# A change to a kernel

A Trainium2 kernel in raw Bass. Each change is traced through the code before it is run; then its result is given, and at the end why.

## The inputs

From the reference program:

~~~python
D_MODEL = 1024
BATCH = 1
SEQ = 1024
DEPTH = 2
GRID_W = 64
CTX_LEN = 256
HEAD_DIM = 64
ROPE_THETA = 10000.0
EPS = 1e-6
ATTN_SCALE = HEAD_DIM ** -0.5
Q_BLOCK = 128
ATT_WIDTH = D_MODEL // 2
ATT_HEADS = ATT_WIDTH // HEAD_DIM
ATT_KV_HEADS = ATT_HEADS // 4
ATT_GROUP = ATT_HEADS // ATT_KV_HEADS
ATT_KV_WIDTH = ATT_KV_HEADS * HEAD_DIM
POOL_WINDOWS = (2, 4, 8, 16)
POOL_WIDTH = D_MODEL // 4
POOL_GROUP_DIM = POOL_WIDTH // len(POOL_WINDOWS)
NA_WIDTH = D_MODEL // 4
NA_HEADS = NA_WIDTH // HEAD_DIM
NA_KH_MAX = 8
NA_KW = 16
MIX_WIDTH = ATT_WIDTH + POOL_WIDTH + NA_WIDTH
IN_SPLITS = (ATT_WIDTH, ATT_KV_WIDTH, ATT_KV_WIDTH, ATT_WIDTH,
             POOL_WIDTH, POOL_WIDTH,
             NA_WIDTH, NA_WIDTH, NA_WIDTH, NA_WIDTH)
IN_OFFSETS = tuple(int(o) for o in np.cumsum((0,) + IN_SPLITS))
IN_WIDTH = IN_OFFSETS[-1]
SPLIT_POINTS = IN_OFFSETS[1:-1]
DEPTH_2 = 1
CHUNK = 64
PLE_DIM = 256
FOX_HEADS = 8
FOX_HEAD_DIM = 64
RWKV_HEADS = 8
DECAY_LORA = 64
def setup_inputs(seed=0):
    out = dict(first_inputs(seed))
    for name, value in second_inputs(seed + 1).items():
        if name != "x":
            out[name + "_2"] = value
    return out
def setup_inputs(seed=0):
    import zlib
    import numpy as np
    out = dict(_drawn_inputs(seed))
    spreads = {}
    factors = {'att_q_gain': 8.0,
     'att_k_gain': 8.0,
     'pool_scale': 3.705,
     'na_q_gain': 8.0,
     'na_k_gain': 8.0,
     'na_rpb': 8.0,
     'k_k_2': 3.84,
     'gn_g_2': 4.255,
     'gn_b_2': 22.029,
     'g_ple_2': 200.0,
     'g_ffn_2': 3.304,
     'conv_b_2': 3.218,
     'p_2': 8.0,
     'w_ple_gate_2': 8.0,
     'w_ple_up_2': 8.0}
    for name, (base, spread) in spreads.items():
        noise = np.random.default_rng([zlib.crc32(name.encode()), seed]).standard_normal(out[name].shape)
        drawn = base * np.exp(spread * noise) if base else spread * noise
        out[name] = __import__('jax').numpy.asarray(drawn.astype(out[name].dtype))
    for name, factor in factors.items():
        out[name] = (out[name] * factor).astype(out[name].dtype)
    return out
~~~

## The kernel

This version passes the check below. Parts that the changes do not touch are left out, as marked.

~~~python
from contextlib import ExitStack
import concourse.bass as bass
import numpy as np
from concourse import mybir
ACT = mybir.ActivationFunctionType
ALU = mybir.AluOpType
AX_X = mybir.AxisListType.X
F32 = mybir.dt.float32
F32R = mybir.dt.float32r
P = 128
D = 1024
KD = D // P
SEQ = 1024
CTX = 256
TOK = SEQ + CTX
HD = 64
GRID_W = 64
ROWS = SEQ // GRID_W
DEPTH = 2
BANK = 512
# ... lines 21 to 28 left out
CHUNK = 64
D_FF = 2816
FF_TILES = D_FF // P
FOX_TILES = 4
C_LOW = 32
R_TILES = 4
R_ALL = 3 * R_TILES + 2
R_HEADS = 2 * R_TILES
N_CHUNKS = SEQ // CHUNK
# ... lines 38 to 77 left out
    for part in (0, C_LOW):
# ... lines 79 to 94 left out
class Counter:
    def __init__(self, eng, sem):
        self.eng, self.sem, self.n = eng, sem, 0
# ... lines 98 to 101 left out
class Program:
    def __init__(self, nc, ins, out, stack):
        self.nc, self.ins, self.out, self.stack = nc, ins, out, stack
        self.acc = stack.enter_context(nc.psum_tensor("acc", [P, 2, 3 * BANK], F32))
        self.aux = stack.enter_context(nc.psum_tensor("aux", [P, 2, BANK], F32))
        self.names = 0
        self.semaphores = []
    def sbuf(self, st, name, shape, dtype=F32, side="left"):
        self.names += 1
        return st.enter_context(self.nc.sbuf_tensor(f"{name}_{self.names}", shape, dtype, side=side))
    def alike(self, st, name, shape):
        with ExitStack() as before:
            plain = self.sbuf(before, name + "_plain", shape)
        return plain, self.sbuf(st, name, shape, F32R)
    def pair(self, st, name, shape, side="left"):
        return (self.sbuf(st, name + "_hi", shape, F32R, side), self.sbuf(st, name + "_lo", shape, F32R, side))
    def sem(self, name):
        self.names += 1
        self.semaphores.append(self.nc.alloc_semaphore(f"{name}_{self.names}"))
        return self.semaphores[-1]
# ... lines 122 to 126 left out
    for _ in range(times):
        pg.nc.tensor.matmul(bank[:, 0:P], pg.dense[:], pg.dense[:], start=True, stop=True)
def weight_tiles(w, col0=0):
    return lambda t: w[bass.ds(t + col0 // P, 1)].rearrange("t p k n -> p (t k) n")
def load(pg, pairs):
    loaded = pg.sem("operands_loaded")
# ... lines 133 to 138 left out
def full(ap):
    return ap.bitcast(F32)
class Weights:
    def __init__(self, pg, st, nk, ahead=None):
        self.ahead = ahead is not None
        if ahead:
            self.raw, self.hi, self.lo = ahead.raw, ahead.hi, ahead.lo
        else:
            self.raw = pg.sbuf(st, "weights", [P, 2, nk, P])
            self.hi, self.lo = pg.pair(st, "weights", [P, 2, nk, P])
        self.ones = pg.ones[:].to_broadcast([P, nk * P]).rearrange("p (k n) -> p k n", n=P)
        self.loaded = [pg.sem("weights_loaded") for _ in range(2)]
        self.rounded, self.parted = pg.sem("weights_rounded"), pg.sem("weights_parted")
        self.first_rounded = pg.sem("first_weights_rounded")
# ... lines 153 to 161 stand in the diff
        self.hi, self.lo = pg.pair(st, "weights", [P, 2, nk, P], side)
    def begin(self):
        self.loaded = [self.pg.sem("ahead_loaded") for _ in range(2)]
        self.rounded, self.parted = self.pg.sem("ahead_rounded"), self.pg.sem("ahead_parted")
        self.extra_loaded = self.pg.sem("ahead_extra")
    def fetch(self, queue):
        for b in range(2):
            queue.dma_start(self.raw[:, b], self.tiles(b)).then_inc(self.loaded[b], 16)
        for dst, src in self.extra:
            queue.dma_start(dst, src).then_inc(self.extra_loaded, 16)
        if self.extra:
            queue.wait_ge(self.extra_loaded, 16 * len(self.extra))
    def high(self, act, b):
        act.wait_ge(self.loaded[b], 16)
        self.pg.nc.scalar.copy(self.hi[:, b], self.raw[:, b]).then_inc(self.rounded, 1)
# ... lines 177 to 182 stand in the diff
        sp.sem_inc(w.loaded[1], 16)
    else:
# ... lines 185 to 195 left out
def part_first(nc, dve, w):
    if w.ahead:
        dve.sem_inc(w.half_parted, 1)
        dve.sem_inc(w.parted, 4)
        return
    dve.sem_inc(w.parted, 2)
    pieces = [(0, slice(0, w.half), w.half_loaded, w.half_parted), (0, slice(w.half, None), w.loaded[0], w.parted),
              (1, slice(0, None), w.loaded[1], w.parted)]
    for j, (b, ks, loaded, parted) in enumerate(pieces):
# ... lines 205 to 234 left out
def multiply(pg, pe, w, rhs, acc, chunks, nk, acc_ready, acc_free, n, turns=1, maker=None, beside=None):
    nc = pg.nc
    def product(b, c0, cn, kr):
        out, cols, k = acc[:, b, c0:c0 + cn], slice(c0, c0 + cn), kr
        hi, lo = rhs[b] if turns == 2 else rhs
# ... lines 240 to 264 left out
        for c0, cn in chunks:
# ... lines 266 to 297 left out
def gemm_store(pg, w_of, n, rhs, z, chunks, nk=KD, func=None, loads=()):
# ... lines 299 to 302 left out
        acc_ready, acc_free, loaded = pg.sem("acc_ready"), pg.sem("acc_free"), pg.sem("operands_loaded")
# ... lines 304 to 328 left out
def gemm_residual(pg, cn, w_of, n, rhs, x, parts, nk, store=None, squares=None, maker_in=None, beside_in=None, x_source=None, ahead=None, following=None, late=False):
# ... lines 330 to 332 left out
    with ExitStack() as st:
        w = Weights(pg, st, nk, ahead)
        maker = maker_in(st) if maker_in else None
# ... lines 336 to 338 left out
        n_here = n - 1 if late else n
# ... lines 340 to 345 left out
        with nc.Block() as block:
# ... lines 347 to 382 left out
            def _(pool):
# ... lines 384 to 386 left out
                part_weights(nc, pool, w, acc_ready, n)
# ... lines 388 to 394 stand in the diff
                if maker:
# ... lines 396 to 432 left out
            def _(act):
                for t in range(len(x_loaded)):
                    act.dma_start(x[:, t, :], x_source[:, t, :]).then_inc(x_loaded[t], 16)
# ... lines 436 to 438 left out
                for t in range(n_here if store is not None or squares else 0):
                    act.wait_ge(acc_free, t + 3)
                    if store is not None:
                        act.dma_start(store[:, t, :], x[:, t, 0:SEQ]).then_inc(stored, 16)
                    if squares:
# ... lines 444 to 446 left out
                    if beside and t >= 2:
# ... lines 448 to 453 stand in the diff
                if store is not None:
                    act.wait_ge(stored, 16 * n_here)
                if following:
                    act.wait_ge(following.rounded, 2)
class Norm:
    def __init__(self, pg, cn, x, h, gain, u, rstd_all):
        self.pg, self.cn, self.x, self.h, self.gain, self.u, self.rstd_all = pg, cn, x, h, gain, u, rstd_all
        self.spread = pg.sem("x_spread")
        self.kept, self.scaled, self.rounded = pg.sem("x_rstd"), pg.sem("x_scaled"), pg.sem("x_rounded")
        self.even_parted, self.odd_parted = pg.sem("even_parted"), pg.sem("odd_parted")
# ... lines 464 to 467 left out
    def ready(self, pe, k):
        if k % 2:
            pe.wait_ge(self.odd_parted, k // 2 + 1)
# ... lines 471 to 473 left out
        nc, pg = self.pg.nc, self.pg
# ... lines 475 to 480 left out
        nc, pg = self.pg.nc, self.pg
        hi, lo = self.h
# ... lines 483 to 489 left out
        hi, lo = self.h
# ... lines 491 to 495 left out
        hi, lo = self.h
# ... lines 497 to 507 left out
def part_tiles(pg, tiles, dst, loads=()):
    nc = pg.nc
    hi, lo = dst
    rounded, parted = pg.sem("rounded"), pg.sem("parted")
    loaded = pg.sem("operands_loaded")
# ... lines 513 to 530 left out
def head_norm(pg, cn, jobs, width, rope):
    nc, I = pg.nc, pg.ins
# ... lines 533 to 535 left out
    with ExitStack() as st:
# ... lines 537 to 542 left out
        loaded, sq_ready, sq_used = pg.sem("operands_loaded"), pg.sem("squares_ready"), pg.sem("squares_used")
        rms_ready, inverted, spread_ready, normed = pg.sem("rms_ready"), pg.sem("inverted"), pg.sem("spread_ready"), pg.sem("normed")
        rot_ready, rot_used, level_ready, done = pg.sem("rot_ready"), pg.sem("rot_used"), pg.sem("level_ready"), pg.sem("done")
        with nc.Block() as block:
# ... lines 547 to 589 left out
            def _(dve):
                dve.wait_ge(rms_ready, 1)
                nc.vector.reciprocal(rstd[:], rstd[:]).then_inc(inverted, 1)
                def scale(j):
                    z, gain = jobs[j]
# ... lines 595 to 597 left out
                def turn(j):
                    z, gain = jobs[j]
# ... lines 600 to 623 left out
class Pair:
    def __init__(self, q, maxima, blocks, v, k=None, keys=None, bias=None):
        self.q, self.k, self.keys, self.maxima, self.blocks, self.v, self.bias = q, k, keys, maxima, blocks, v, bias
def pair_attention(pg, cn, pairs, q_cols, totals, ring, first_idle, beside=None, mask=None, parts=None):
# ... lines 628 to 632 left out
    for p, pair in enumerate(pairs):
        first_exp.append(len(exps))
        for q0, qn, tiles in pair.blocks:
# ... lines 636 to 649 left out
    for b, (first, last, p, q0, qn) in enumerate(blocks):
        begin = 2 * (last + lag) + 3
# ... lines 652 to 686 left out
    for e, (p, blk, i, t, q0, qn, skip, masked) in enumerate(exps):
        whole = exps[blocks[blk][0] + 1][6] == 0
# ... lines 689 to 699 left out
    with ExitStack() as st:
# ... lines 701 to 714 left out
        out_copied, summed, inverted = pg.sem("out_copied"), pg.sem("summed"), pg.sem("inverted")
        spread, divided = pg.sem("spread"), pg.sem("divided")
        first_copied, part_rounded, parted = pg.sem("first_copied"), pg.sem("part_rounded"), pg.sem("parted")
# ... lines 718 to 734 left out
        with nc.Block() as block:
            @block.tensor
            def _(pe):
# ... lines 738 to 803 left out
                def sums(blk):
# ... lines 805 to 827 left out
            def _(act):
                def prep(p, i):
                    pair, b, cols = pairs[p], p % 2, slice(0, pairs[p].q.shape[-1])
# ... lines 831 to 875 left out
            def _(dve):
                def first_copies():
                    pair, cols, rows = pairs[0], slice(0, pairs[0].q.shape[-1]), halves[1]
# ... lines 879 to 883 left out
                def part_pair(p, hh):
                    pair, b, cols, rows, other = pairs[p], p % 2, slice(0, pairs[p].q.shape[-1]), halves[hh], halves[1 - hh]
# ... lines 886 to 910 left out
                def add(e):
                    dve.wait_ge(exp_done, per_exp * (e + 1))
                    if dve_before[e]:
                        former = max(d for d in dve_adds if d < e)
                        dve.wait_ge(pool_added, pool_before[former + 1])
                    nc.vector.tensor_tensor(beside, probs[:, (e - 1) % ring], probs[:, e % ring], ALU.add).then_inc(dve_added, 1)
# ... lines 917 to 983 left out
    nc, I = pg.nc, pg.ins
# ... lines 985 to 1002 left out
        turned, copied, rounded, rest_cleared = pg.sem("turned"), pg.sem("turn_copied"), pg.sem("keys_rounded"), pg.sem("rest_cleared")
# ... lines 1004 to 1100 left out
def neighbour_attention(pg, cn, units, v_of, pooling_in, ahead):
# ... lines 1102 to 1104 left out
    groups, by_dve, by_act, before = [], [], [], [0]
    for i, (p, qb, pieces, bias, tiles) in enumerate(units):
# ... lines 1107 to 1113 left out
    with ExitStack() as st:
# ... lines 1115 to 1117 left out
        ctx_max, neg_max, sums, inv_sums = (pg.sbuf(st, k, [P, 2, 2]) for k in ("ctx_max", "neg_max", "sums", "inv_sums"))
# ... lines 1119 to 1202 left out
                def copy(t):
                    i, hh, first, m = groups[t]
                    dve.wait_ge(turned, t + 1)
                    if i >= 2:
                        dve.wait_ge(out_ready, i - 1)
                    nc.vector.tensor_copy(probs_t[:, i % 2, hh, first:first + m], banks[t % 3][:, 0:m * P].rearrange("p (a n) -> p a n", n=P)).then_inc(dve_copied, 1)
# ... lines 1209 to 1233 left out
                def copy(t):
                    i, hh, first, m = groups[t]
                    act.wait_ge(turned, t + 1)
                    if i >= 2:
                        act.wait_ge(out_ready, i - 1)
                    nc.scalar.copy(probs_t[:, i % 2, hh, first:first + m], banks[t % 3][:, 0:m * P].rearrange("p (a n) -> p a n", n=P)).then_inc(act_copied, 1)
# ... lines 1240 to 1271 left out
class Modulation:
    def __init__(self, pg, cn, rows, l, mod, given, groups, slots, banks):
        self.pg, self.cn, self.rows, self.l, self.mod, self.groups, self.slots, self.banks = pg, cn, rows, l, mod, groups, slots, banks
        self.act_c, bias, gain, self.gains = given
        self.bias, self.gain = bias[:, l], gain[:, l]
        self.loaded = [pg.sem("weights_loaded") for _ in slots]
        self.acc_ready, self.copied, self.turned, self.added = pg.sem("mod_ready"), pg.sem("row_copied"), pg.sem("rows_turned"), pg.sem("mod_added")
        self.own = pg.sem("gains_made")
    def fetch(self, queue, i):
        n = len(self.slots)
        if i >= n:
            queue.wait_ge(self.acc_ready, i - n + 1)
        first = 4 * self.groups[i]
        tiles = self.pg.ins["w_mod"][self.l, first:first + 4].rearrange("t p k n -> p t k n")
        queue.dma_start(self.slots[i % n], tiles).then_inc(self.loaded[i % n], 16)
# ... lines 1287 to 1302 left out
    def add(self, dve, i):
        dve.wait_ge(self.turned, i + 1)
        first = 4 * self.groups[i]
        turned = self.banks[i % 2][:, P:2 * P].rearrange("p (c r) -> p c r", r=32)[:, :, 0:2]
        self.pg.nc.vector.tensor_tensor(self.mod[:, first:first + 4, :], turned, self.bias[:, first:first + 4].unsqueeze(2).to_broadcast([P, 4, 2]),
                                        ALU.add).then_inc(self.added, 1)
# ... lines 1309 to 1314 left out
def opening(pg, cn, x, scratch, mod, given, cond, weights):
    nc, I = pg.nc, pg.ins
    act_c, bias, gain, gains = given
    total, squares, _, rstd_all = scratch
    raw, w_hi, w_lo = weights
# ... lines 1320 to 1409 left out
class Pooling:
    def __init__(self, pg, st, l, z, out, parts):
        self.pg, self.l, self.z, self.out = pg, l, z, out
        self.parts, first = [], POOL_PAD
        for s0, n in parts:
            self.parts.append((s0, n, first))
            first += n + POOL_PAD
        self.end = first - POOL_PAD
        self.chunks = [(tile, c0, cw) for tile in range(2) for c0, cw in (BOTH if len(parts) == 2 else MAIN)]
        self.inv = pg.sbuf(st, "inv_count", [P, 2, TOK])
        self.wts = pg.sbuf(st, "pool_w", [P, 2, P])
        self.scale = pg.sbuf(st, "pool_scale", [P, 2])
        self.pad = [pg.sbuf(st, "padded", [P, 2, self.end + POOL_PAD]) for _ in range(2)]
        self.loaded, self.own, self.cleared, self.pooled = pg.sem("pool_loaded"), pg.sem("pool_step"), pg.sem("weights_cleared"), pg.sem("pooled")
        self.plan = [("clear", 0, 0), ("clear", 1, 0)]
        for tile in range(2):
            self.plan += [("copy", tile, part) for part in range(len(parts))]
            self.plan += [("level", tile, level) for level in range(2 * tile + 2)]
            self.plan += [("mean", tile, part) for part in range(len(parts))]
            self.plan += [("less", tile, part) for part in range(len(parts))]
    def sync(self, sp):
        I, l = self.pg.ins, self.l
# ... lines 1432 to 1437 left out
    def begin(self, pool):
        self.pg.nc.gpsimd.memset(self.wts[:], 0.0).then_inc(self.cleared, 1)
        self.step = Counter(pool, self.own)
    def advance(self, pool, first, last):
        g, z, step = self.pg.nc.gpsimd, self.z, self.step
        for kind, tile, i in self.plan[first:last]:
# ... lines 1444 to 1459 left out
            else:
# ... lines 1461 to 1465 left out
                else:
                    done = g.tensor_tensor(z[:, tile, s0:s0 + n], mid, z[:, tile, s0:s0 + n], ALU.subtract)
# ... lines 1468 to 1480 left out
    nc, I = pg.nc, pg.ins
    last = l == DEPTH - 1
    narrow = MAIN if last else BOTH
    tiles = [(t, mix[:, t], narrow if t < 4 else BOTH) for t in range(6)]
# ... lines 1485 to 1496 left out
        gain = (0 if j < 4 else 1) if j < 6 else (2 if j < 8 else 3)
# ... lines 1498 to 1529 left out
        raw, w_hi, w_lo = weights
        gains = pg.sbuf(st, "gains", [P, 4])
        ones = pg.ones[:].to_broadcast([P, KD * P]).rearrange("p (k n) -> p k n", n=P)
        hi, lo = h
        stage, _, cos, sin, rstd, turned, level, free = spare
# ... lines 1535 to 1537 left out
        loaded = [pg.sem("weights_loaded") for _ in range(2)]
        rounded, parted, small = pg.sem("weights_rounded"), pg.sem("weights_parted"), pg.sem("operands_loaded")
# ... lines 1540 to 1555 left out
                def fetch(j):
                    sp.dma_start(raw[:, j % 2], I["w_in"][l, tiles[j][0]]).then_inc(loaded[j % 2], 16)
# ... lines 1558 to 1734 left out
    def __init__(self, pg, tiles, dst, gate, gates_dram, loads):
        self.pg, self.tiles, self.h, self.gates_dram, self.loads = pg, tiles, dst, gates_dram, loads
        self.n, self.gate, self.ring = len(tiles), gate, gate.shape[1]
        self.gate_loaded = [pg.sem("gate_loaded") for _ in range(self.ring)]
        self.loaded, self.gated, self.rounded = pg.sem("operands_loaded"), pg.sem("gated"), pg.sem("rounded")
        self.even_parted, self.odd_parted = pg.sem("even_parted"), pg.sem("odd_parted")
# ... lines 1741 to 1762 left out
        hi, lo = self.h
# ... lines 1764 to 1767 left out
        hi, lo = self.h
# ... lines 1769 to 1773 left out
        hi, lo = self.h
# ... lines 1775 to 1781 left out
def first_block(pg, cn, x_dram, arena, square_parts, after):
    nc, I = pg.nc, pg.ins
    gates_dram = nc.dram_tensor("mixer_gates", (P, KD, TOK), F32, kind="Internal").ap()
# ... lines 1785 to 1849 left out
        pair_attention(pg, cn, [query_pair(p) for p in range(4)], SEQ + q_ctx * P, [by_head(5), total[:]], 4, 12 if last else 4, by_head(4))
    pg.end_section()
    ahead = Ahead(pg, early, KD, weight_tiles(pg.ins["w_out"][l]))
# ... lines 1853 to 1877 left out
    nk, n = KD + 2, KD
# ... lines 1879 to 1883 left out
        maker = maker_in([gate[:, 0], gate[:, 1]], rstd_all[:])
# ... lines 1885 to 1981 left out
    hi, lo = merged
    nk = FOX_TILES
# ... lines 1984 to 1989 left out
        summed, rounded, merged_parted = pg.sem("summed"), pg.sem("rounded"), pg.sem("merged_parted")
# ... lines 1991 to 2056 left out
        pair_attention(pg, cn, [forgetting_pair(p) for p in range(FOX_TILES)], SEQ,
                       [k[:, 0, :].rearrange("p (h n) -> p h n", h=2), total[:]], 3, 24, mask=causal[:, 1, :], parts=parts)
def branches(pg, cn, x, x_store, ahead, names, cols, ops, tail, end_decay, minus_c, drams):
    nc, I = pg.nc, pg.ins
# ... lines 2061 to 2117 left out
    part = lambda t, c: ops[:, t, c * BANK:(c + 1) * BANK]
    shift_index = lambda s: s - slot_of(first_shifted, 0)
    extra = [pg.acc[:, b, 2 * BANK:3 * BANK] for b in range(2)]
    with ExitStack() as st:
        hi, lo = pg.pair(st, "h", [P, KD, SEQ])
        raw_w = pg.sbuf(st, "weights", [P, 2, KD, P])
        pairs = [(ahead.hi, ahead.lo), pg.pair(st, "weights", [P, 2, KD, P])]
        w_hi, w_lo = pairs[1]
# ... lines 2126 to 2130 left out
        raw = pg.sbuf(st, "raw", [P, 1 + SEQ])
# ... lines 2132 to 2137 left out
        squares, last_square = tile(0), tile(2)
# ... lines 2139 to 2142 left out
        loaded = [pg.sem("weights_loaded") for _ in range(2)]
        rounded, parted, small = pg.sem("weights_rounded"), pg.sem("weights_parted"), pg.sem("operands_loaded")
# ... lines 2145 to 2161 left out
        logs_ready, summed, sums_turned, c_stored = pg.sem("logs_ready"), pg.sem("summed"), pg.sem("sums_turned"), pg.sem("c_stored")
        minus_kept = pg.sem("minus_kept")
        def product(out, j, k, c):
            b, at = j % 2, slice(c * BANK, (c + 1) * BANK)
            high, low = pairs[j >= 2]
# ... lines 2167 to 2175 left out
        with nc.Block() as block:
            @block.sync
            def _(sp):
                def fetch(j):
                    sp.dma_start(raw_w[:, j % 2], I[kinds[j][1]][kinds[j][2]]).then_inc(loaded[j % 2], 16)
# ... lines 2181 to 2543 left out
def rwkv_scan(pg, cn, z, a_in, b_in, end_decay, tail):
    nc, I = pg.nc, pg.ins
# ... lines 2546 to 2555 left out
    for t0 in range(0, n_tiles + 2, 2):
# ... lines 2557 to 2560 left out
        done, begun = 0, 0
# ... lines 2562 to 2569 left out
    for t, s, _ in order:
# ... lines 2571 to 2581 left out
    with ExitStack() as st:
# ... lines 2583 to 2599 left out
        loaded, made = pg.sem("masks_loaded"), pg.sem("inner_made")
# ... lines 2601 to 2609 left out
        def buffers(t):
            c = t % 2
            return levels_t[:, c], levels[:, c], invs[:, c], invs_t[:, c], gs[:, c], ps[:, c]
        with nc.Block() as block:
# ... lines 2614 to 2617 left out
            def _(pe):
# ... lines 2619 to 2692 left out
                def outer(t, ci, s):
                    n, b, rows = 2 * t + ci, t % 4, halves[ci]
                    pair = lambda ap, p: ap[:, p, n * CHUNK:(n + 1) * CHUNK]
# ... lines 2696 to 2858 left out
def rwkv_finish(pg, cn, z, cols, y, bonus_dram, parts, loads, minus_row, causal, c_parts):
    nc, I = pg.nc, pg.ins
    hi, lo = parts
    per_tile = SEQ // P
    with ExitStack() as st:
# ... lines 2864 to 2869 left out
        beside, c_loaded, rounded = pg.sem("attention_operands_loaded"), pg.sem("c_loaded"), pg.sem("operands_rounded")
        loaded, bonus_loaded, eps_made = pg.sem("operands_loaded"), pg.sem("bonus_loaded"), pg.sem("eps_made")
# ... lines 2872 to 2877 left out
        with nc.Block() as block:
# ... lines 2879 to 2954 left out
            def _(dve):
                tt, stt = nc.vector.tensor_tensor, nc.vector.scalar_tensor_tensor
                nc.vector.memset(eps[:], GN_EPS).then_inc(eps_made, 1)
                def low(p):
                    dve.wait_ge(y_rounded, p + 1)
                    tt(lo[:, p, :], bonus[:, p, :], full(hi[:, p, :]), ALU.subtract).then_inc(y_parted, 1)
# ... lines 2961 to 2964 left out
                tt(c_parts[C_LOW:C_LOW + 2 * FOX_TILES], c_sum, full(c_parts[0:2 * FOX_TILES]), ALU.subtract).then_inc(c_parted, 1)
# ... lines 2966 to 2969 left out
                for p in range(R_TILES):
# ... lines 2971 to 2978 left out
                    if p:
                        low(p - 1)
                low(R_TILES - 1)
                dve.wait_ge(c_parted, 1)
                dve.wait_ge(y_parted, R_TILES)
# ... lines 2984 to 2989 stand in the diff
        self.pg, self.hi, self.lo, self.sums, self.raws, self.first_made, self.n_clear = pg, hi, lo, sums, raws, first_made, n_clear
        self.loaded = [pg.sem("pair_loaded") for _ in raws]
        self.summed, self.rounded, self.parted = pg.sem("weight_sums"), pg.sem("weights_rounded"), pg.sem("weights_parted")
        self.made = pg.sem("products_made")
    def fetch(self, queue, i, tiles):
        n = len(self.raws)
        for dst, tile in zip(self.raws[i % n], tiles):
            queue.dma_start(dst, tile).then_inc(self.loaded[i % n], 16)
# ... lines 2998 to 3006 left out
    def add(self, pool, i):
        tt = self.pg.nc.gpsimd.tensor_tensor
        first, second = self.raws[i % len(self.raws)]
        a11, a12, a21, a22 = first[:, 0:HALF], first[:, HALF:], second[:, 0:HALF], second[:, HALF:]
        s1, s2, s3, s4 = (self.sums[:, s] for s in range(4))
        self.wait_loaded(pool, i)
        if i:
            pool.wait_ge(self.parted, SEVEN * i)
        tt(s1, a21, a22, ALU.add).then_inc(self.summed, 1)
        pool.wait_ge(self.summed, 4 * i + 1)
        tt(s2, s1, a11, ALU.subtract).then_inc(self.summed, 1)
        tt(s3, a11, a21, ALU.subtract).then_inc(self.summed, 1)
        pool.wait_ge(self.summed, 4 * i + 2)
        tt(s4, a12, s2, ALU.subtract).then_inc(self.summed, 1)
    def high(self, act, i, o):
        if i:
            act.wait_ge(self.made, SEVEN * (i - 1) + o + 1)
        elif o >= self.n_clear:
            act.wait_ge(self.first_made, 2)
        if LEFT[o][0] == "S":
            act.wait_ge(self.summed, 4 * i + int(LEFT[o][1]))
        else:
            self.wait_loaded(act, i)
        self.pg.nc.scalar.copy(self.hi[:, o], self.block(i, o)).then_inc(self.rounded, 1)
# ... lines 3031 to 3036 stand in the diff
        self.hi, self.lo, self.whole = operands
        self.spread, self.scaled, self.rounded = pg.sem("x_spread"), pg.sem("x_scaled"), pg.sem("x_rounded")
        self.even_parted, self.odd_parted = pg.sem("even_parted"), pg.sem("odd_parted")
        self.added, self.sum_rounded, self.sum_parted = pg.sem("x_sums"), pg.sem("sums_rounded"), pg.sem("sums_parted")
        self.sums = [RIGHT.index(name) for name in ("T2", "T1", "T3", "T4")]
        self.added_as = {"T1": 1, "T2": 2, "T3": 3, "T4": 4}
# ... lines 3043 to 3051 left out
        nc, pg = self.pg.nc, self.pg
# ... lines 3053 to 3077 left out
        nc, pg = self.pg.nc, self.pg
# ... lines 3079 to 3105 left out
class SevenSums:
    def __init__(self, pg, made, banks, held):
        self.pg, self.made, self.banks = pg, made, banks
        self.first, self.level, self.other = held
        self.first_kept, self.bank_free = pg.sem("first_kept"), pg.sem("bank_free")
# ... lines 3111 to 3120 left out
    def step(self, dve, i, o, dst):
        tt = self.pg.nc.vector.tensor_tensor
        done = (SEVEN - 1) * i + o - 1
        dve.wait_ge(self.made, SEVEN * i + o + 1)
# ... lines 3125 to 3130 left out
        elif o == 3:
            dve.wait_ge(self.bank_free, (SEVEN - 1) * i + 1)
# ... lines 3133 to 3138 left out
            op = tt(dst[1], self.other, bank, ALU.add)
        else:
# ... lines 3141 to 3147 stand in the diff
    jobs = [(p0, n, t) for p0, n in parts for t in range(KD)]
    n_up, tail = FF_TILES, parts[-1][0]
# ... lines 3150 to 3164 stand in the diff
        conv, conv_b = [taps[:, j, :] for j in range(3)], taps[:, 3, :]
        taps_loaded = pg.sem("taps_loaded")
        x_flat = x[:].rearrange("p k n -> p (k n)")
        raws = [(raw_w[:, 0], raw_w[:, 1]), tuple(x[:, k, :].rearrange("p (k n) -> p k n", n=P) for k in (0, 1))]
        raw = [x_flat[:, HALF * SEQ + t * (2 + SEQ):HALF * SEQ + (t + 1) * (2 + SEQ)] for t in range(2)]
        u, u_gate = [more[0][:], x[:, KD - 1, :]], more[1][:]
        kept_sum = x_flat[:, 2 * SEQ:4 * SEQ].rearrange("p (j n) -> p j n", n=BANK)
# ... lines 3172 to 3178 stand in the diff
        ring = [held[:].rearrange("p a n -> p (a n)")[:, 0:SEQ], more[1][:]]
# ... lines 3180 to 3188 stand in the diff
        g_stored, g_loaded = [pg.sem("g_stored") for _ in range(2)], [pg.sem("g_loaded") for _ in range(2)]
        g_rounded, g_parted = pg.sem("g_rounded"), pg.sem("g_parted")
# ... lines 3191 to 3195 left out
        up_tiles = lambda i: [w_up[t] for t in (i, i + FF_TILES)]
        def wait_slot(eng, t):
            if t < n_slots:
                eng.wait_ge(w.made, SEVEN * final + t // 2 + 1)
            else:
                eng.wait_ge(d_made, KD * (1 if t - n_slots < parts[0][1] else 2))
# ... lines 3202 to 3213 stand in the diff
                    sp.wait_ge(gated, i + 1)
                    sp.dma_start(g_dram[:, i, :], u[i % 2]).then_inc(g_stored[i % 2], 16)
                def down_weights(q):
# ... lines 3217 to 3219 left out
                    sp.dma_start(raw_w[:, q % 2, 0:n], w_down[t, :, p0:p0 + n, :]).then_inc(d_loaded[q % 2], 16)
                def fetch_g(t):
# ... lines 3222 to 3224 left out
                    sp.dma_start(stage[t % 2], g_dram[:, t, :]).then_inc(g_loaded[t % 2], 16)
                def fetch_x(k):
                    sp.dma_start(x[:, k, :], x_dram[:, k, :]).then_inc(x_loaded[k], 16)
                for i in range(n_up - 2):
                    if i + 2 < n_pairs:
                        sp.wait_ge(w.parted, SEVEN * (i + 1))
# ... lines 3231 to 3259 left out
            def _(pe):
                def three(out, o, j, start, stop):
                    nc.tensor.matmul(out, w.hi[:, o, j, :], operands[0][:, o, j, :], start=start, stop=False)
                    nc.tensor.matmul(out, w.hi[:, o, j, :], operands[1][:, o, j, :], start=False, stop=False)
# ... lines 3264 to 3270 stand in the diff
                        for c in range(2):
                            out, hi, lo = first_banks[b][c], maker.half(operand_hi, k, c), maker.half(operand_lo, k, c)
                            nc.tensor.matmul(out, f_hi[:, b, k, :], hi, start=(k == 0), stop=False)
                            nc.tensor.matmul(out, f_hi[:, b, k, :], lo, start=False, stop=False)
                            mm = nc.tensor.matmul(out, f_lo[:, b, k, :], hi, start=False, stop=(k == KD - 1))
                        if k == KD - 1:
                            mm.then_inc(first_made, 1)
                for i in range(n_pairs):
                    for o in range(SEVEN):
                        pe.wait_ge(w.parted, SEVEN * i + o + 1)
                        if i:
                            post.wait_bank(pe, i, o)
                        else:
                            if 2 <= o < 6:
                                pe.wait_ge(first_copied, o // 2)
                            if o in maker.sums:
                                pe.wait_ge(maker.sum_parted, maker.sums.index(o) + 1)
# ... lines 3288 to 3292 left out
                for q, (p0, n, t) in enumerate(jobs):
# ... lines 3294 to 3296 left out
                    else:
                        pe.wait_ge(post.first_kept, n_pairs)
                        pe.wait_ge(post.bank_free, (SEVEN - 1) * final + (1, 4)[q])
# ... lines 3300 to 3312 left out
                    mm = nc.tensor.matmul(pg.aux[:, 0, t:t + 1], total[:, t * P:(t + 1) * P], cn["mean"][:, 0:1], start=True, stop=True)
# ... lines 3314 to 3326 stand in the diff
                    pool.wait_ge(d_loaded[b], 16 * (q // 2) + 16)
                    if q < 2:
                        pool.wait_ge(w.made, SEVEN * final + 2 * q + 2)
                    else:
                        pool.wait_ge(d_made, q - 1)
                    nc.gpsimd.tensor_tensor(d_hi[:, b, 0:n], raw_w[:, b, 0:n], ones[:, 0:n], ALU.mult).then_inc(d_rounded, 1)
                    pool.wait_ge(d_rounded, q + 1)
                    nc.gpsimd.tensor_tensor(d_lo[:, b, 0:n], raw_w[:, b, 0:n], full(d_hi[:, b, 0:n]), ALU.subtract).then_inc(d_parted, 1)
            @block.scalar
            def _(act):
# ... lines 3337 to 3340 left out
                def tap(i, t):
# ... lines 3342 to 3346 left out
                    else:
                        act.wait_ge(post.bank_free, (SEVEN - 1) * (i - 1) + (5, 6)[t])
# ... lines 3349 to 3352 left out
                    nc.scalar.activation((u[i % 2], u_gate)[t], raw[t][:, 1:SEQ + 1], ACT.Identity, scale=col(conv[1]), bias=col(conv_b)).then_inc(tapped, 1)
# ... lines 3354 to 3367 stand in the diff
                act.wait_ge(maker.added, 4)
                for b in range(2):
# ... lines 3370 to 3372 left out
                    w.high(act, 0, 3 + b)
# ... lines 3374 to 3402 left out
            def _(dve):
# ... lines 3404 to 3409 stand in the diff
                    dve.wait_ge(g_rounded, t + 1)
                    nc.vector.tensor_tensor(slots[1][:, t % n_slots, :], stage[t % 2], full(slots[0][:, t % n_slots, :]), ALU.subtract).then_inc(g_parted, 1)
# ... lines 3412 to 3429 left out
                for i in range(n_pairs):
# ... lines 3431 to 3435 left out
                    dve.wait_ge(post.bank_free, (SEVEN - 1) * (i + 1))
# ... lines 3437 to 3447 left out
                add_squares(KD - 1)
# ... lines 3449 to 3455 stand in the diff
    qk_dram, v_dram = dram("queries_keys_spill", (P, 2 * FOX_TILES, SEQ)), dram("values_spill", (P, SEQ // P, FOX_TILES * P))
    pg.c_dram = dram("forget_sums_spill", (2 * FOX_TILES, SEQ))
    with ExitStack() as st:
        gain = lambda name: (lambda k: cols[name][:, k:k + 1])
        with ExitStack() as join:
            with ExitStack() as mix:
                with ExitStack() as attended:
# ... lines 3463 to 3480 left out
                    fox_parts = pg.pair(join, "y_fox", [P, FOX_TILES, SEQ])
                    forgetting_attention(pg, cn, y_fox, k, v_tok, c_parts, minus_c, minus_row, causal, fox_parts)
                pg.end_section()
                merged = pg.pair(join, "merged", [P, KD, SEQ])
                ahead = Ahead(pg, join, KD, weight_tiles(I["w_out_2"]))
# ... lines 3486 to 3494 stand in the diff
        gemm_gated_residual(pg, weight_tiles(I["w_ple_gate_2"]), weight_tiles(I["w_ple_up_2"]), I["p_2"], h, xT, pg.out, norm)
# ... lines 3496 to 3502 left out
def build(nc, ins, out):
    with ExitStack() as stack:
# ... lines 3505 to 3512 left out
        cn["head_mean"] = full(cn["head_mean_r"][:])
        x_dram = nc.dram_tensor("x_between", (P, KD, SEQ), F32, kind="Internal").ap()
        names = ("g_mix_2", "g_ffn_2", "g_ple_2", "w0_2", "a0_2", "k_k_2", "k_a_2", "r_k_2", "gn_g_2", "gn_b_2", "mu_shift_2")
        cols = {k: pg.sbuf(stack, k, list(ins[k].shape)) for k in names}
        minus_c, end_decay = pg.sbuf(stack, "minus_c", [P, SEQ // P, 2 * FOX_TILES]), pg.sbuf(stack, "end_decay", [P, R_TILES, N_CHUNKS])
# ... lines 3518 to 3523 stand in the diff
        turning = ExitStack()
# ... lines 3525 to 3543 left out
        begun = ExitStack()
# ... lines 3545 to 3551 stand in the diff
        "r_k_2", "gn_g_2", "gn_b_2", "w_o_fox_2", "w_o_rwkv_2", "w_out_2", "g_ffn_2", "w_up_2", "conv_w_2",
        "conv_b_2", "w_down_2", "g_ple_2", "w_ple_gate_2", "w_ple_up_2"]
_TOKENS = ("x", "ctx", "p_2")
_COLUMNS = ("c", "c_ctx", "norm_gain", "b_mod", "pool_scale", "g_mix_2", "w0_2", "a0_2", "k_k_2", "k_a_2", "r_k_2",
            "gn_g_2", "gn_b_2", "g_ffn_2", "conv_w_2", "conv_b_2", "g_ple_2", "mu_shift_2")
# ... lines 3557 to 3563 left out
def lay_out(name, a):
# ... lines 3565 to 3578 left out
    if name == "na_rpb":
        side = GRID_W - 1 - (a.shape[-1] // 2)
        return np.pad(a, ((0, 0), (0, 0), (0, 0), (side, side)))
    return a
def kernel(**inputs):
# ... lines 3584 to 3596 left out
    ins = {name: nc.dram_tensor(f"in_{name}", a.shape, mybir.dt.from_np(a.dtype), kind="ExternalInput").ap()
# ... lines 3598 to 3602 left out
~~~

## The check

Each version is built for the chip and then run in the instruction-level simulator with its race detector on. The run must end, and the outputs must be finite and agree with the reference within bounds. A version can fail by a data race, a semaphore race, a deadlock, NaN or inf, wrong values, a read of memory that it has not written, or a refusal by the build. The simulator fills memory that was never written with NaN and refuses most reads of bytes that still belong to an earlier tile.

## Change 1, to the kernel above

~~~diff
--- before.py
+++ after.py
@@ -153,9 +153,12 @@
         self.half = nk // 2
         self.half_loaded, self.half_parted = pg.sem("half_loaded"), pg.sem("half_parted")
 class Ahead:
-    def __init__(self, pg, st, nk, tiles, raw=None, side="left", extra=()):
+    def __init__(self, pg, st, nk, tiles, raw=None, side="left", extra=(), parts=None):
         self.pg, self.tiles, self.extra = pg, tiles, extra
         self.raw = pg.sbuf(st, "weights", [P, 2, nk, P]) if raw is None else raw
+        if parts:
+            self.hi, self.lo = parts
+            return
         if side == "right":
             with ExitStack() as over:
                 self.plain = pg.sbuf(over, "after_weights", [P, 4 * nk * P], side=side)
@@ -177,6 +180,10 @@
     def low(self, pool, b):
         pool.wait_ge(self.rounded, b + 1)
         self.pg.nc.gpsimd.tensor_tensor(self.lo[:, b], self.raw[:, b], full(self.hi[:, b]), ALU.subtract).then_inc(self.parted, 1)
+    def last_high(self, act):
+        pass
+    def last_low(self, pool):
+        pool.wait_ge(self.parted, 2)
 def stream_weights(sp, tile_of, w, n):
     if w.ahead:
         sp.sem_inc(w.loaded[0], 16)
@@ -388,7 +395,7 @@
                 if following:
                     for b in range(2):
                         following.low(pool, b)
-                    pool.wait_ge(following.parted, 2)
+                    following.last_low(pool)
             @block.vector
             def _(dve):
                 dve.sem_inc(acc_free, 2)
@@ -448,6 +455,8 @@
                         beside.keep(act, t - 2)
                     if following and t in (4, 5):
                         following.high(act, t - 4)
+                    if following and t == n_here - 2:
+                        following.last_high(act)
                 if squares and not late:
                     act.wait_ge(mean_ready, 1)
                     nc.scalar.activation(pg.rstd[:, 0:width // P], pg.aux[:, 0, 0:width // P], ACT.Sqrt, bias=cn["eps"][:]).then_inc(rms_ready, 1)
@@ -2984,6 +2993,7 @@
 LEFT = ("A11", "S2", "A12", "S1", "S3", "S4", "A22")
 RIGHT = ("B11", "T2", "B21", "T1", "T3", "B22", "T4")
 SEVEN = len(LEFT)
+EARLY = 3
 HALF = KD // 2
 class SevenWeights:
     def __init__(self, pg, hi, lo, sums, raws, first_made, n_clear):
@@ -3031,6 +3041,38 @@
     def low(self, pool, i, o):
         pool.wait_ge(self.rounded, SEVEN * i + o + 1)
         self.pg.nc.gpsimd.tensor_tensor(self.lo[:, o], self.block(i, o), full(self.hi[:, o]), ALU.subtract).then_inc(self.parted, 1)
+def up_buffers(pg, st):
+    shape = [P, SEVEN, HALF, P]
+    plain, w_hi = pg.alike(st, "weights_hi", shape)
+    w_lo = pg.sbuf(st, "weights_lo", shape, F32R)
+    shape = [P, SEVEN, HALF, BANK]
+    operand_hi = pg.sbuf(st, "operand_hi", shape, F32R)
+    whole, operand_lo = pg.alike(st, "operand_lo", shape)
+    sums = pg.sbuf(st, "weight_sums", [P, 4, HALF, P])
+    return plain, (w_hi, w_lo), (operand_hi, operand_lo, whole), sums, pg.sbuf(st, "weights", [P, 2, KD, P])
+def first_tiles(part):
+    return part[:].rearrange("p o j n -> p (o j n)")[:, EARLY * HALF * P:].rearrange("p (b k n) -> p b k n", b=2, n=P)
+class FirstUp(Ahead):
+    def __init__(self, pg, st, buffers, tiles):
+        _, self.w_parts, _, self.sums, self.raw_w = buffers
+        super().__init__(pg, st, KD, lambda b: tiles(0)[b], parts=[first_tiles(part) for part in self.w_parts])
+        self.pair_tiles = tiles(1)
+    def begin(self):
+        super().begin()
+        self.pair = SevenWeights(self.pg, *self.w_parts, self.sums, [(self.raw_w[:, 0], self.raw_w[:, 1])], None, SEVEN)
+    def fetch(self, queue):
+        super().fetch(queue)
+        self.pair.fetch(queue, 0, self.pair_tiles)
+    def last_high(self, act):
+        for o in range(EARLY):
+            self.pair.high(act, 0, o)
+    def last_low(self, pool):
+        self.pair.add(pool, 0)
+        for o in range(EARLY):
+            self.pair.low(pool, 0, o)
+        super().last_low(pool)
+        pool.wait_ge(self.pair.summed, 4)
+        pool.wait_ge(self.pair.parted, EARLY)
 class SevenNorm:
     def __init__(self, pg, cn, x, operands, gain, kept_sum, first_made):
         self.pg, self.cn, self.x, self.gain, self.kept_sum, self.first_made = pg, cn, x, gain, kept_sum, first_made
@@ -3141,7 +3183,7 @@
             dve.wait_ge(self.bank_free, (SEVEN - 1) * i + 4)
             op = tt(dst[2], self.level, bank, ALU.add)
         op.then_inc(self.bank_free, 1)
-def feed_forward(pg, cn, x, x_dram, g_dram, gain):
+def feed_forward(pg, cn, x, x_dram, g_dram, gain, buffers):
     nc, I = pg.nc, pg.ins
     w_up, w_down = I["w_up_2"], I["w_down_2"]
     parts = [(0, 7), (7, 7), (14, 8)]
@@ -3150,15 +3192,9 @@
     n_pairs = n_up - 1
     final = n_pairs - 1
     with ExitStack() as st:
-        shape = [P, SEVEN, HALF, BANK]
-        operand_hi = pg.sbuf(st, "operand_hi", shape, F32R)
-        whole, operand_lo = pg.alike(st, "operand_lo", shape)
+        up_buffers(pg, st)
+        plain, w_parts, (operand_hi, operand_lo, whole), sums, raw_w = buffers
         operands = (operand_hi, operand_lo)
-        shape = [P, SEVEN, HALF, P]
-        plain, w_hi = pg.alike(st, "weights_hi", shape)
-        w_parts = (w_hi, pg.sbuf(st, "weights_lo", shape, F32R))
-        sums = pg.sbuf(st, "weight_sums", [P, 4, HALF, P])
-        raw_w = pg.sbuf(st, "weights", [P, 2, KD, P])
         held = pg.sbuf(st, "held", [P, 3, BANK])
         more = [pg.sbuf(st, "more", [P, SEQ]) for _ in range(2)]
         taps = pg.sbuf(st, "conv_w_and_b", [P, 4, 2 * FF_TILES])
@@ -3172,7 +3208,7 @@
         slots = [op[:].rearrange("p o j n -> p (o j n)").rearrange("p (s n) -> p s n", n=SEQ) for op in operands]
         n_slots = 2 * SEVEN
         d_hi, d_lo = (part[:].rearrange("p o j n -> p (o j n)")[:, 0:2 * KD * P].rearrange("p (b k n) -> p b k n", b=2, n=P) for part in w_parts)
-        f_hi, f_lo = (part[:].rearrange("p o j n -> p (o j n)")[:, 3 * HALF * P:].rearrange("p (b k n) -> p b k n", b=2, n=P) for part in w_parts)
+        f_hi, f_lo = (first_tiles(part) for part in w_parts)
         sums_flat = sums[:].rearrange("p s j n -> p (s j n)")
         stage = [sums_flat[:, 0:SEQ], sums_flat[:, SEQ:]]
         total = plain[:].rearrange("p o j n -> p (o j n)")[:, 2 * KD * P:2 * KD * P + SEQ]
@@ -3180,9 +3216,8 @@
         ones = pg.ones[:].to_broadcast([P, KD * P]).rearrange("p (k n) -> p k n", n=P)
         banks = [pg.acc[:, b // 3, b % 3 * BANK:(b % 3 + 1) * BANK] for b in range(6)] + [pg.aux[:, 1, :]]
         first_banks = [(banks[2], banks[3]), (banks[4], banks[5])]
-        first_loaded, first_rounded, first_parted = [pg.sem("first_loaded") for _ in range(2)], pg.sem("first_rounded"), pg.sem("first_parted")
         first_made, first_copied = pg.sem("first_made"), pg.sem("first_copied")
-        w = SevenWeights(pg, w_parts[0], w_parts[1], sums, raws, first_made, 3)
+        w = SevenWeights(pg, w_parts[0], w_parts[1], sums, raws, first_made, EARLY)
         maker = SevenNorm(pg, cn, x, (operand_hi, operand_lo, whole), gain, kept_sum, first_made)
         post = SevenSums(pg, w.made, banks, [held[:, a, :] for a in range(3)])
         tapped, cleared, conv_done, gelu_done, gated = pg.sem("tapped"), pg.sem("cleared"), pg.sem("conv_done"), pg.sem("gelu_done"), pg.sem("gated")
@@ -3202,12 +3237,9 @@
         with nc.Block() as block:
             @block.sync
             def _(sp):
-                for b, tile in enumerate(up_tiles(0)):
-                    sp.dma_start(raw_w[:, b], tile).then_inc(first_loaded[b], 16)
+                sp.sem_inc(w.loaded[0], 32)
                 for j, source in enumerate([I["conv_w_2"][j] for j in range(3)] + [I["conv_b_2"]]):
                     sp.dma_start(taps[:, j, :], source).then_inc(taps_loaded, 16)
-                sp.wait_ge(first_parted, 2)
-                w.fetch(sp, 0, up_tiles(1))
                 sp.wait_ge(maker.added, 4)
                 w.fetch(sp, 1, up_tiles(2))
                 def store(i):
@@ -3264,7 +3296,6 @@
                     return nc.tensor.matmul(out, w.lo[:, o, j, :], operands[0][:, o, j, :], start=False, stop=stop)
                 maker.tensor(pe)
                 keep_busy(pg, pg.acc[:, 0], 22)
-                pe.wait_ge(first_parted, 2)
                 for k in range(KD):
                     maker.ready(pe, k)
                     for b in range(2):
@@ -3314,13 +3345,13 @@
                 mm.then_inc(mean_ready, 1)
             @block.gpsimd
             def _(pool):
-                for b in range(2):
-                    pool.wait_ge(first_rounded, b + 1)
-                    nc.gpsimd.tensor_tensor(f_lo[:, b], raw_w[:, b], full(f_hi[:, b]), ALU.subtract).then_inc(first_parted, 1)
+                pool.sem_inc(w.summed, 4)
+                pool.sem_inc(w.parted, EARLY)
                 maker.gpsimd(pool)
                 for i in range(n_pairs):
-                    w.add(pool, i)
-                    for o in range(SEVEN):
+                    if i:
+                        w.add(pool, i)
+                    for o in range(0 if i else EARLY, SEVEN):
                         w.low(pool, i, o)
                 for q, (p0, n, t) in enumerate(jobs):
                     b = q % 2
@@ -3354,14 +3385,9 @@
                 def gelu(i):
                     act.wait_ge(conv_done, 4 * i + 2)
                     nc.scalar.activation(u[i % 2], u[i % 2], ACT.Gelu_apprx_tanh).then_inc(gelu_done, 1)
-                for b in range(2):
-                    act.wait_ge(first_loaded[b], 16)
-                    nc.scalar.copy(f_hi[:, b], raw_w[:, b]).then_inc(first_rounded, 1)
+                act.sem_inc(w.rounded, EARLY)
                 maker.scalar(act)
-                w.high(act, 0, 0)
                 maker.round_sum(act, 0)
-                w.high(act, 0, 1)
-                w.high(act, 0, 2)
                 maker.round_sum(act, 1)
                 maker.round_sum(act, 2)
                 act.wait_ge(first_made, 2)
@@ -3404,6 +3430,7 @@
                 maker.vector(dve)
                 maker.sums_by_vector(dve)
                 stt = nc.vector.scalar_tensor_tensor
+                dve.wait_ge(maker.odd_parted, HALF)
                 for t in range(2):
                     nc.vector.memset(raw[t][:, 0:2], 0.0).then_inc(cleared, 1)
                 def part_g(t):
@@ -3449,7 +3476,7 @@
                 dve.wait_ge(rms_ready, 1)
                 nc.vector.reciprocal(pg.rstd[:, 0:SEQ // P], pg.rstd[:, 0:SEQ // P]).then_inc(inverted, 1)
                 dve.wait_ge(inverted, 1)
-def second_block(pg, cn, x_dram, names, cols, minus_c, end_decay, arena, hold, started):
+def second_block(pg, cn, x_dram, names, cols, minus_c, end_decay, arena, hold, up_early, started):
     nc, I = pg.nc, pg.ins
     dram = lambda name, shape: nc.dram_tensor(name, shape, F32, kind="Internal").ap()
     gates_dram, bonus_dram = dram("gates_spill", (P, 2 * KD, SEQ)), dram("bonus_spill", (P, R_TILES, SEQ))
@@ -3486,9 +3513,10 @@
                 gemm_merge(pg, w_rwkv, w_fox, (y_rwkv, fox_parts), gates_dram, merged, ahead)
             xT = pg.sbuf(st, "xT", [P, KD, SEQ], side="right")
             squares = pg.sbuf(join, "squares", [P, 3, SEQ])
-            gemm_residual(pg, cn, weight_tiles(I["w_out_2"]), KD, merged, xT, [(0, SEQ, None)], KD, store=x_dram, squares=[squares[:, b] for b in range(3)], x_source=x_dram, ahead=ahead)
+            first_up = FirstUp(pg, join, up_early, lambda i: [I["w_up_2"][t] for t in (i, i + FF_TILES)])
+            gemm_residual(pg, cn, weight_tiles(I["w_out_2"]), KD, merged, xT, [(0, SEQ, None)], KD, store=x_dram, squares=[squares[:, b] for b in range(3)], x_source=x_dram, ahead=ahead, following=first_up)
         pg.end_section()
-        feed_forward(pg, cn, xT, x_dram, dram("feed_forward_spill", (P, FF_TILES, SEQ)), gain("g_ffn_2"))
+        feed_forward(pg, cn, xT, x_dram, dram("feed_forward_spill", (P, FF_TILES, SEQ)), gain("g_ffn_2"), up_early)
         pg.end_section()
         h = pg.pair(st, "h", [P, KD, SEQ])
         norm = lambda u, rstd_all: Norm(pg, cn, xT, h, gain("g_ple_2"), u, rstd_all)
@@ -3518,6 +3546,8 @@
         pg.rstd = pg.sbuf(stack, "rstd_by_token", [P, TOK // P])
         hold = ExitStack()
         with ExitStack() as over:
+            up_early = up_buffers(pg, over)
+        with ExitStack() as over:
             pg.sbuf(over, "ahead_of_squares", [P, 14 * TOK + 3 * BANK])
             square_parts = pg.sbuf(over, "square_parts", [P, 2, BANK], F32R)
         arena = pg.sbuf(hold, "arena", [P, 24 * D])
@@ -3545,7 +3575,7 @@
         after = lambda raw: Ahead(pg, begun, KD, weight_tiles(ins["w_fox"], 2 * FOX_TILES * P), raw, "right", [(cols["g_mix_2"][:], ins["g_mix_2"])])
         started = first_block(pg, cn, x_dram, arena, square_parts, after)
         turning.close()
-        second_block(pg, cn, x_dram, names, cols, minus_c, end_decay, arena, hold, (started, begun))
+        second_block(pg, cn, x_dram, names, cols, minus_c, end_decay, arena, hold, up_early, (started, begun))
 _INS = ["x", "c", "ctx", "c_ctx", "norm_gain", "w_mod", "b_mod", "w_in", "att_q_gain", "att_k_gain", "pool_w",
         "pool_scale", "na_q_gain", "na_k_gain", "na_rpb", "w_out", "p_2", "g_mix_2", "b_f_2", "g_qnorm_2",
         "g_knorm_2", "mu_shift_2", "w_decay_up_2", "w0_2", "w_aaa_up_2", "a0_2", "w_gate_up_2", "k_k_2", "k_a_2",
~~~

### Trace

1. Hunks in order.
- `Ahead.__init__` takes `parts`, and with it skips allocating hi/lo.
- `Ahead` gains `last_high` (empty) and `last_low` (waits `parted` 2).
- `gemm_residual`: pool calls `following.last_low`; act calls `following.last_high` at `t == n_here - 2`.
- `EARLY = 3`; new `up_buffers`, `first_tiles`, `FirstUp`.
- `feed_forward` takes `buffers` and re-reserves the same shapes, with the weights ahead of the operands. `f_hi`/`f_lo` come from `first_tiles`. The `first_loaded`/`first_rounded`/`first_parted` semaphores go.
- SP: the first loads become `sp.sem_inc(w.loaded[0], 32)`. PE loses `first_parted`. Pool pre-increments `summed` by 4 and `parted` by 3. Act pre-increments `rounded` by 3. DVE gains a wait on `odd_parted`.
- `second_block` and `build` pass `up_early`, made under a stack that closes at once.

2. Bytes of `up_buffers` per partition, from its base: w_hi 7·4·128·4 = 14336 (0..14336), w_lo ..28672, operand_hi 57344 (..86016), operand_lo ..143360, sums 8192 (..151552), raw_w 8192 (..159744).

3. Is the base in `feed_forward` the base of `up_early`? `feed_forward` holds 159744 + held 6144 + more 8192 + taps 704 = 174784 on the left, and xT takes 32768 on the right, 207552 in all. The SBUF page of the Trainium skill gives about 208 KiB usable, 212992. The 98304-byte `arena` cannot be live beside that, so `hold` must be closed there. The left base is then the point after `rstd_by_token`, where `up_early` was made. The shapes and order match, so the old handles name the re-reserved bytes. The total is the same as before, since only the order inside it changed.

4. Does the early work in `gemm_residual` write over live bytes? Printed `join` allocations: fox_parts 32768, merged 65536, ahead 24576, squares 12288, the new `weights` raw 8192. If they stack from the base they end at 143360, exactly where sums begins. Early writes: hi 0..14336 and lo 14336..28672, inside fox_parts, which is last used in `gemm_merge` before `pg.end_section()` or the next block; sums and raw_w lie above every `join` tensor. The new raw covers 135168..143360, its own bytes. What `mix` holds and on which side is left out, as are any allocations in `gemm_residual` at lines 336 to 338. The printed sums fit with no overlap.

5. `FirstUp` fetch. `super().fetch` loads `tiles(0)[b]`, w_up[0] and w_up[22], into raw with 16 on each `loaded[b]`. `pair.fetch(queue, 0, ...)` loads w_up[1] and w_up[23] into raw_w, two DMAs on the single `pair.loaded[0]`, 32 in all. Both are needed by any reader; `wait_loaded` is left out but served the same count before. These are the tiles that `up_tiles(0)` and `up_tiles(1)` gave.

6. Can act and pool block each other in `gemm_residual`? n_here = 8. Act runs `high` at t = 4 and 5, then at t = 6 `last_high`: o=0 (A11) needs the load, o=1 (S2) needs summed 2, o=2 (A12) needs the load. `n_clear = SEVEN` keeps `first_made` (None) from being touched. Pool reaches `pair.add` after `part_weights` and two `low` calls, which need rounded 1 and 2, already issued by act at t = 4, 5. At t = 6 act has already passed acc_free 9, so with its start of 2 the accumulators of tiles 0..6 were consumed. The last weight tile, 7, reuses the buffer of tile 5, whose product is therefore done. Pool can reach `add`: s1 makes summed 1, s2 and s3 make 2 and 3, s4 makes 4. Act proceeds and rounds three; pool's `low` meets rounded 1, 2, 3. No cycle appears. For the first block's `Ahead`, `last_high` is empty and `last_low` is the old wait.

7. Is everything complete at the block's end? Pool waits `parted` 2, `summed` 4 and `pair.parted` 3. Each `low` waited on act's `rounded`, so hi is complete too, and both loads were consumed. PE in `feed_forward` therefore needs no `first_parted`: f_hi/f_lo were finished before the prior block ended.

8. Semaphores in `feed_forward`. loaded[0] starts with 32, then pair 1 goes to `raws[1]` and loaded[1]; pair 2 brings loaded[0] to 64, matching the old sequence. summed: 4 after the pre-increment; `add(pool, 1)` waits 5 after its s1. parted: 3, then o=3..6 bring 7, which is what `add(1)` waits for (SEVEN·1) and what SP waits before refilling raw_w. rounded: 3 by act, then `w.high(act, 0, 3)` gives 4, which `w.low(pool, 0, 3)` waits for. Each pre-increment stands first on the queue that later increments the same counter, so no later increment can stand in for it.

9. Overwrite of the first tiles: blocks o=3..6 are the f_hi/f_lo bytes. `high` with o ≥ EARLY at i = 0 waits `first_made` 2, raised after both first products at k = 7. `low` waits on that `rounded`. Blocks 0..2 end at 6144 bytes, where `first_tiles` starts (3·4·128·4 = 6144). Disjoint.

10. Removed waits: SP once waited `first_parted` before refilling raw_w with pair 1; raw_w now already holds pair 1 while the first tile sits in its own raw. Nothing loads over it until pair 2. The plain alias of w_hi is used as `total` only late.

11. DVE memsets touch x tile 4 columns 0..1 and tile 5 columns 2..3. The new wait for odd_parted 4 covers the odd tiles; PE's `ready` for k = 7 waits the same 4, so it is reachable. Who parts the even tiles is left out; the wait only adds order.

12. Operands are legal: GpSimd and ScalarE touch SBUF only, with dtypes as before. The riskiest access is the early write of w_hi/w_lo/sums/raw_w under live `join` tensors; `parts=[first_tiles(...)]` inside dead fox_parts, with `join` ending at 143360, closes it on the printed lines. The unseen placement of `mix` tensors remains the doubt. The forecast is a pass.

Verdict before the run: it passes the check (chance of passing: 77 in 100).

### Result

The version passed the check. It also gave the right result on a Trainium2 chip.

## Why change 1 passed

A near version read memory that it had not written, or went out of bounds:

~~~text
RuntimeError: Attempt to read data for sbuf tensor weights_hi_628 (id: 189) accessed memory that's potentially conflicting with
  - weights_hi_24 (line 111, 
~~~

From that version to this one:

~~~diff
--- before.py
+++ after.py
@@ -3184,5 +3184,5 @@
             op = tt(dst[2], self.level, bank, ALU.add)
         op.then_inc(self.bank_free, 1)
-def feed_forward(pg, cn, x, x_dram, g_dram, gain):
+def feed_forward(pg, cn, x, x_dram, g_dram, gain, buffers):
     nc, I = pg.nc, pg.ins
     w_up, w_down = I["w_up_2"], I["w_down_2"]
@@ -3193,5 +3193,6 @@
     final = n_pairs - 1
     with ExitStack() as st:
-        plain, w_parts, (operand_hi, operand_lo, whole), sums, raw_w = up_buffers(pg, st)
+        up_buffers(pg, st)
+        plain, w_parts, (operand_hi, operand_lo, whole), sums, raw_w = buffers
         operands = (operand_hi, operand_lo)
         held = pg.sbuf(st, "held", [P, 3, BANK])
@@ -3516,5 +3517,5 @@
             gemm_residual(pg, cn, weight_tiles(I["w_out_2"]), KD, merged, xT, [(0, SEQ, None)], KD, store=x_dram, squares=[squares[:, b] for b in range(3)], x_source=x_dram, ahead=ahead, following=first_up)
         pg.end_section()
-        feed_forward(pg, cn, xT, x_dram, dram("feed_forward_spill", (P, FF_TILES, SEQ)), gain("g_ffn_2"))
+        feed_forward(pg, cn, xT, x_dram, dram("feed_forward_spill", (P, FF_TILES, SEQ)), gain("g_ffn_2"), up_early)
         pg.end_section()
         h = pg.pair(st, "h", [P, KD, SEQ])
~~~

The early weights are written in `gemm_residual` and read in the next section, so the change could most easily break on the name under which they are read. `FirstUp` rounds `tiles(0)` into `first_tiles` and blocks 0 to 2 of pair 0 through `up_early`. `feed_forward` calls `up_buffers(pg, st)` only to reserve the bytes again, drops its result, and unpacks `plain, w_parts, (operand_hi, operand_lo, whole), sums, raw_w = buffers`. Writer and reader thus share one tensor at one address: both allocations start after `rstd_by_token`, with equal shapes and order.

The near version unpacked the fresh `up_buffers(pg, st)`. Its message names a read of `weights_hi_628` that conflicts with `weights_hi_24`. The first is likely the new reservation and the second the one made in `build`; the reader is likely the first `f_hi` matmul, but the cut message names no instruction. The deciding rule follows from the message, the check and the diff together: most reads through one tensor of bytes last written through another are refused, even at the same address.

The bytes also survive. If the printed `join` tensors stack from the base, the first tiles and blocks 0 to 2 lie inside `fox_parts`, already consumed by `gemm_merge`, and those tensors end at 143360, where `sums` begins. The near version on a chip: not run.

The trace in hindsight. Step 3 decided it, with steps 2 and 4, but as a matter of addresses: "the old handles name the re-reserved bytes" is true, yet it does not say that a fresh handle on those bytes would be refused. Step 12 ranks the overlap with `join` as riskiest, while the near version broke on the tensor name. Step 10 misnames a load: `w.fetch(sp, 0, up_tiles(1))` fills `raw_w` with pair 0, so "pair 1" is false there in both places, as step 8 puts pair 1 in `raws[1]`; its conclusion stands. The byte sums recount to 143360, 159744 and 207552, and the counts of `summed`, `parted` and `rounded` hold. Step 4 rests on the unseen `mix` tensors and lines of `gemm_residual`, step 6 on the unseen body of `part_weights`, step 5 on `wait_loaded`, step 10 on unseen uses of `total`. The pass settles those placement and wait doubts for the simulator, and the chip run gave the right result.

To carry over. When a change fills a buffer in one section for use after its space is reserved again, check that the reader uses the tensor object that was written as well as the same address. Then check that no live tensor covers those bytes in between.
